# A change to a kernel

A Trainium2 kernel in Tile. Each change is traced through the code before it is run; then its result is given, and at the end why.

## The inputs

From the reference program:

~~~python
D_MODEL = 1024
BATCH = 1
SEQ = 256
DEPTH = 2
GRID_W = 64
CTX_LEN = 256
EPS = 1e-6
N_DIR = 2
D_CONV = D_MODEL // 4
D_MLSTM = D_MODEL // 2
D_LRU = D_MODEL // 4
D_MIX = D_CONV + D_MLSTM + D_LRU
CONV_WIDTH = 31
MLSTM_HEADS = 4
MLSTM_HD = D_MLSTM // MLSTM_HEADS
MLSTM_CHUNK = 128
LRU_HEADS = 4
LRU_BW = D_LRU // LRU_HEADS
LRU_CONV_WIDTH = 4
LRU_C = 8.0
SPLITS = (D_CONV, D_CONV, D_MLSTM, D_MLSTM, D_MLSTM, D_MLSTM,
          N_DIR * MLSTM_HEADS, N_DIR * MLSTM_HEADS, D_LRU, D_LRU)
IN_COLS = sum(SPLITS)
N_GROUPS = 4
EXPERTS_PER_GROUP = 4
N_EXPERTS = N_GROUPS * EXPERTS_PER_GROUP
TOP_K = 2
D_EXPERT = 512
kernel_name = 'hybrid_conv_mlstm_rglru_hmoe_dit'
~~~

The reference program's inputs, by name, type and shape:

~~~text
x: float32 [1, 256, 1024]
c: float32 [1, 1024]
ctx: float32 [1, 256, 1024]
c_ctx: float32 [1024]
w_mod: float32 [2, 1024, 6144]
b_mod: float32 [2, 6144]
norm1_g: float32 [2, 1024]
norm2_g: float32 [2, 1024]
w_in: float32 [2, 1024, 3088]
conv_w: float32 [2, 31, 256]
conv_b: float32 [2, 256]
conv_ln_g: float32 [2, 256]
conv_ln_b: float32 [2, 256]
mlstm_b_i: float32 [2, 2, 4]
mlstm_b_f: float32 [2, 2, 4]
mlstm_norm_g: float32 [2, 512]
lru_conv_w: float32 [2, 2, 4, 256]
lru_conv_b: float32 [2, 2, 256]
lru_w_a: float32 [2, 2, 4, 64, 64]
lru_b_a: float32 [2, 2, 256]
lru_w_x: float32 [2, 2, 4, 64, 64]
lru_b_x: float32 [2, 2, 256]
lru_lambda: float32 [2, 2, 256]
w_out: float32 [2, 1024, 1024]
w_rg: float32 [2, 1024, 4]
b_rg: float32 [2, 4]
w_re: float32 [2, 1024, 16]
b_re: float32 [2, 16]
w_gate: float32 [2, 16, 1024, 512]
w_up: float32 [2, 16, 1024, 512]
w_down: float32 [2, 16, 512, 1024]
final_g: float32 [1024]
~~~

## The kernel

This version passes the check below. Parts that the changes do not touch are left out, as marked.

~~~python
from contextlib import ExitStack
import concourse.bass as bass
import concourse.tile as tile
from concourse import mybir
from concourse._compat import with_exitstack
F32 = mybir.dt.float32
F32R = mybir.dt.float32r
I32 = mybir.dt.int32
AF = mybir.ActivationFunctionType
OP = mybir.AluOpType
AX = mybir.AxisListType
P = 128
D = 1024
KC = 8
NE = 16
EPS = 1e-6
BIG = 1e30
DH = 128
NTAP = 31
C_IDENT, C_MB0, C_MB1, C_TRI0, C_TRI1, C_STRICT, C_IOTA = [128 * i for i in range(7)]
C_MISC = 128 * 7
NCONST = C_MISC + 32
RING = 7
OVER = 6
RING2 = (1, 1)
ORDER = [4 * g + j for j in range(4) for g in (0, 2, 1, 3)]
@with_exitstack
def hybrid_kernel(ctx, tc, x, c, cx, c_ctx, w_mod, b_mod, norm1_g, norm2_g, w_in, conv_w, conv_b, conv_ln_g,
                  conv_ln_b, mlstm_b_i, mlstm_b_f, mlstm_norm_g, lru_conv_w, lru_conv_b, lru_w_a, lru_b_a,
                  lru_w_x, lru_b_x, lru_lambda, w_out, w_rg, b_rg, w_re, b_re, w_gate, w_up, w_down, final_g,
                  consts, out, dbg=None):
    nc = tc.nc
    V, S, G, T = nc.vector, nc.scalar, nc.gpsimd, nc.tensor
    keep = ctx.enter_context(tc.tile_pool(name="keep", bufs=1))
    ring = ctx.enter_context(tc.tile_pool(name="ring", bufs=RING))
    dram = ctx.enter_context(tc.tile_pool(name="dram", bufs=1, space=bass.MemoryType.DRAM))
    box = {}
    def show(name, ap):
        if dbg is not None and name in dbg:
            nc.sync.dma_start(dbg[name], ap)
    Yd = dram.tile([NE, P, D], F32, name="Yd", tag="Yd")
    cnt = [0]
    def bank(shape=(P, 512)):
        cnt[0] += 1
        return box["ps"].tile(list(shape), F32, tag="ps", name=f"ps{cnt[0]}", bufs=box["nps"])
    def kt(shape, dt=F32, name=None, tag=None, bufs=1):
        return keep.tile(list(shape), dt, name=name, tag=tag or name, bufs=bufs)
    blob = kt([P, NCONST], name="blob")
    nc.scalar.dma_start(blob[:, 0:P], consts[:, 0:P])
    ident = blob[:, C_IDENT:C_IDENT + P]
    maskb = [blob[:, C_MB0:C_MB0 + P], blob[:, C_MB1:C_MB1 + P]]
    tri = [blob[:, C_TRI0:C_TRI0 + P], blob[:, C_TRI1:C_TRI1 + P]]
# ... lines 53 to 58 left out
    def halves(a):
        return a[0].rearrange("(i p) d -> p i d", p=P)
    def hload(a, name, tag, pool=None):
        t = (pool or keep).tile([P, 2, D], F32, name=name, tag=tag, bufs=1)
        nc.sync.dma_start(t, halves(a))
        return t
    def pair(tag, name, dt=F32):
        return [kt([P, 4, 512], dt, name=f"{name}{h}", tag=f"{tag}{h}") for h in "ab"]
    ones = kt([P, P], name="ones")
    V.memset(ones, 1.0)
    def rows(a, s, **kw):
        return a.rearrange(s, **kw)
# ... lines 71 to 82 left out
    col = {}
    rtall = kt([P, 4, P], name="rtall", tag="uLa")
    rts = []
    for gi, grp in enumerate(groups):
        rt = rtall[:, gi]
        o = 0
        for name, ap in grp:
# ... lines 90 to 92 left out
            o += n
        rts.append((rt, o))
        if gi == 1:
            nc.scalar.dma_start(blob[:, P:], consts[:, P:])
    def columns(gi):
        rt, o = rts[gi]
        pc = kt([P, o], name=f"pc{gi}")
        ps = bank()
        T.transpose(ps[:, :o], rt[:o, :], ident[:o, :o])
        V.tensor_copy(pc, ps[:, :o])
        for name, _ in groups[gi]:
            _, o0, n = col[name]
            col[name] = pc[:, o0:o0 + n]
    cS = kt([P, KC, 32], name="cS")
    V.memset(cS, 0.0)
    cwh = kt([P, 2 * NTAP * 2], name="cwh")
# ... lines 109 to 111 left out
    def first_columns():
        columns(0)
        S.activation(cS[:, :, 0], col["c"], AF.Silu)
        S.activation(cS[:, :, 1], col["cc"], AF.Silu)
    def other_columns():
# ... lines 117 to 124 left out
        V.tensor_scalar(lt, lam, -1.0, 0.0, op0=OP.mult, op1=OP.max)
        V.scalar_tensor_tensor(lsp, lam, -1.0, lam, op0=OP.mult, op1=OP.min)
        S.activation(lsp, lsp, AF.Exp)
        S.activation(lsp, lsp, AF.Ln, bias=onec)
        V.tensor_tensor(lsp, lsp, lt, op=OP.add)
        V.tensor_scalar(scol, lsp, -4.0, None, op0=OP.mult)
        V.tensor_scalar(snh, lsp, 2.0, None, op0=OP.mult)
    bif, brt = [], []
    for l in range(2):
        t = kt([P, 16], name=f"bif{l}")
        nc.scalar.dma_start(t[:, 0:8], mlstm_b_i[l].rearrange("d h -> (d h)").partition_broadcast(P))
        nc.scalar.dma_start(t[:, 8:16], mlstm_b_f[l].rearrange("d h -> (d h)").partition_broadcast(P))
        bif.append(t)
        t = kt([P, 20], name=f"brt{l}")
        nc.scalar.dma_start(t[:, 0:4], b_rg[l].partition_broadcast(P))
        nc.scalar.dma_start(t[:, 4:20], b_re[l].partition_broadcast(P))
        brt.append(t)
    modc = [kt([P, 48, 2], name=f"modc{l}") for l in range(2)]
    s1 = [kt([P, KC, 2], name=f"s1_{l}") for l in range(2)]
    s2 = [kt([P, KC, 2], name=f"s2_{l}") for l in range(2)]
    wn = [0]
    def wtile(src, shape, pool=None):
        wn[0] += 1
        t = (pool or ring).tile(list(shape), F32, tag="w", name=f"w{wn[0]}")
        nc.sync.dma_start(t, src)
        return t
    def split(eng, hi, lo, raw):
        S.copy(hi, raw)
        eng.tensor_tensor(lo, raw, hi.bitcast(F32), op=OP.subtract)
    def wsplit(w, a):
        raw = wcols(w, a)
        wn[0] += 1
        hi, lo = [ring.tile([P, KC, 256], F32R, tag="w", name=f"w{wn[0]}{p}") for p in "hl"]
        for hf in range(2):
            sl = slice(4 * hf, 4 * hf + 4)
            split((V, G)[hf], hi[:, sl], lo[:, sl], raw[:, sl])
        return hi, lo
    def wcols(w, a, n=256):
        return wtile(w[:, a:a + n].rearrange("(k p) f -> p k f", p=P), [P, KC, n])
    def mod_mm(l, q, tmp):
        ps = bank()
        for hf in range(2):
            w = wcols(w_mod[l], q * 512 + hf * 256)
            for k in range(KC):
                j = k % 4
                T.matmul(ps[32 * j:32 * j + 32, hf * 256:hf * 256 + 256], cS[:, k, :], w[:, k, :],
                         start=(k < 4), stop=(k >= 4))
        mp = tmp.tile([P, 512], F32, tag="t2", name=f"mp{l}_{q}")
        S.copy(mp, ps)
        return mp
    def mod_fin(l, q, mp):
        ps2 = bank([P, 4, P])
        for f in range(4):
            T.transpose(ps2[:, f, :], mp[:, f * P:f * P + P], ident)
        mc = modc[l][:, 4 * q:4 * q + 4, :]
        V.tensor_reduce(mc, ps2.rearrange("p f (j m) -> p f m j", m=32)[:, :, 0:2, :], axis=AX.X, op=OP.add)
        b = col[f"bm{l}"][:, 4 * q:4 * q + 4]
        V.tensor_tensor(mc, mc, b.unsqueeze(2).to_broadcast([P, 4, 2]), op=OP.add)
    def mod_pair(l, q, tmp):
        mod_fin(l, q, mod_mm(l, q, tmp))
    def mod_scale(dst, l, ch, g):
        for m in range(2):
            V.scalar_tensor_tensor(dst[l][:, :, m], modc[l][:, 8 * ch:8 * ch + 8, m], 1.0,
                                   col[g][:, 8 * l:8 * l + 8], op0=OP.add, op1=OP.mult)
    def gate_rows(l, ch, pool, tag, ms, bufs=1):
        g = {}
        for m in ms:
            t = pool.tile([P, D], F32, tag=tag, name=f"gr{l}_{ch}_{m}", bufs=bufs)
            for hf in range(2):
                ps = bank()
                for f in range(4):
                    k = 8 * ch + 4 * hf + f
                    T.transpose(ps[:, f * P:f * P + P], modc[l][:, k, m:m + 1].to_broadcast([P, P]), ident)
                S.copy(t[:, hf * 512:hf * 512 + 512], ps)
            g[m] = t
        return g
    def rstd_of(src, tmp, tag="t4"):
        cnt[0] += 1
        ss = tmp.tile([P, 4], F32, tag="sm", name=f"ss{cnt[0]}")
        junk = tmp.tile([P, D], F32, tag=tag, name=f"jk{cnt[0]}")
        S.activation(junk, src, AF.Square, accum_out=ss[:, 0:1])
        V.tensor_scalar(ss[:, 1:2], ss[:, 0:1], 1.0 / D, EPS, op0=OP.mult, op1=OP.add)
        G.tensor_tensor(ss[:, 2:3], ss[:, 1:2], mhalf[:, 0:1], op=OP.pow)
        return ss[:, 2:3], junk
    def norm_nat(h, tmp, tag="t4"):
        xs = []
        for i in range(2):
            r, xn = rstd_of(h[:, i, :], tmp, tag)
            V.tensor_scalar(xn, h[:, i, :], r, None, op0=OP.mult)
            xs.append(xn)
        return xs
    def norm_T(xs, m, l, sc, ch, dst, lo, c0, perm, tmp):
        for kp in range(4):
            ps = bank([P, 2, 2, P])
            for kk in range(2):
                k = 2 * kp + kk
                for i in range(2):
                    T.transpose(ps[:, kk, i, :], xs[i][:, k * P:k * P + P], ident)
            k2 = slice(2 * (kp % 2), 2 * (kp % 2) + 2)
            d = dst[kp // 2][:, k2, c0:c0 + 256]
            if lo is None:
                raw = d
            else:
                cnt[0] += 1
                raw = tmp.tile([P, 2, 256], F32, "t2", f"un{cnt[0]}")
            for kk in range(2):
                k = 2 * kp + kk
                o = raw[:, kk]
                src = ps[:, kk].rearrange("p i t -> p (i t)")
                if perm:
                    o = o.rearrange("p (w r) -> p r w", r=4)
                    src = src.rearrange("p (r w) -> p r w", r=4)
                if kk == 0:
                    S.activation(o, src, AF.Identity, bias=modc[l][:, 8 * ch + k, m:m + 1],
                                 scale=sc[l][:, k, m:m + 1])
                else:
                    V.tensor_scalar(o, src, sc[l][:, k, m:m + 1], modc[l][:, 8 * ch + k, m:m + 1],
                                    op0=OP.mult, op1=OP.add)
            if lo is not None:
                split(V, d, lo[kp // 2][:, k2, c0:c0 + 256], raw)
    def thin1(w, srcs, nt, tmp, name):
        ps = bank()
        n = nt * P
        for si, src in enumerate(srcs):
            for k in range(KC):
                j = k % 4
                T.matmul(ps[32 * j:32 * j + 32, :n], w[:, k, :], src[k // 4][:, k % 4, :n],
                         start=(si == 0 and k < 4), stop=(si == len(srcs) - 1 and k >= 4))
        sb = tmp.tile([P, 512], F32, tag="t2", name=f"{name}s")
        S.copy(sb[:, :n], ps[:, :n])
        return sb
    def thin2(sb, nt):
        ps2 = bank([P, 4, P])
        for i in range(nt):
            T.transpose(ps2[:, i, :], sb[:, i * P:i * P + P], ident)
        return ps2.rearrange("p i (j m) -> p i m j", m=32)[:, 0:nt]
    def mixer(l, hs, fill):
        last = l == 1
        nseq = 1 if last else 2
        NO = 256 * nseq
        nto = 2 * nseq
        with tc.tile_pool(name=f"mx{l}", bufs=1, reuse_waits="tile") as mx, \
                tc.tile_pool(name=f"mp{l}", bufs=1, space=bass.MemoryType.PSUM, reuse_waits="tile") as mps:
            box["ps"], box["nps"] = mps, 8
            NB = {"t2": 4, "t4": 4, "q4": 6, "sm": 4}
            class tmp:
                @staticmethod
                def tile(shape, dt, tag, name, bufs=None):
                    return mx.tile(list(shape), dt, tag=tag, name=name, bufs=bufs or NB[tag])
            def t4(name, shape):
                return tmp.tile(shape, F32, "t4", f"{name}{l}")
            def q4(name, shape):
                return tmp.tile(shape, F32, "q4", f"{name}{l}")
            def t2(name, shape=(P, 512)):
                return tmp.tile(shape, F32, "t2", f"{name}{l}")
            def sm(name, shape, dt=F32, tag=None):
                return mx.tile(list(shape), dt, name=f"{name}{l}", tag=tag or name)
            def pump(n=1):
                for _ in range(n):
                    late = box.pop("late", None)
                    if fill:
                        box["late"] = fill.pop(0)(tmp)
                    if late:
                        late()
            if l == 0:
                first_columns()
                mp0 = mod_mm(0, 0, tmp)
                hs = [hload(x, "xl", "hl"), hload(cx, "xc", "B", mx)]
                other_columns()
                mod_fin(0, 0, mp0)
                mod_pair(0, 1, tmp)
            xs = [norm_nat(h, tmp) for h in hs]
            if l == 0:
                mod_pair(0, 2, tmp)
                mod_pair(0, 3, tmp)
                mod_scale(s1, 0, 1, "n1")
            uh = pair("uT", f"uh{l}", F32R)
            ul = pair("uL", f"ul{l}", F32R)
            for m in range(2):
                norm_T(xs[m], m, l, s1, 0, uh, ul, 256 * m, last and m == 0, tmp)
            def U(u, k):
                return u[k // 4][:, k % 4, :]
            def zT(w, c0, n):
                ps = bank()
                hi, lo = w
                j = 0
                for a, b in ((hi, uh), (lo, uh), (hi, ul)):
                    for k in range(KC):
                        T.matmul(ps[:, :n], a[:, k, c0:c0 + P], U(b, k)[:, :n], start=(j == 0), stop=(j == 3 * KC - 1))
                        j += 1
                return ps
            def znat(ws, i):
                ps = bank()
                for hp, (hi, lo) in enumerate(ws):
                    j = 0
                    for a, b in ((hi, uh), (lo, uh), (hi, ul)):
                        for k in range(KC):
                            T.matmul(ps[:, 256 * hp:256 * hp + 256], U(b, k)[:, i * P:i * P + P], a[:, k, :],
                                     start=(j == 0), stop=(j == 3 * KC - 1))
                            j += 1
                return ps
# ... lines 326 to 338 left out
            AB = sm("AB", [P, 4, 64])
# ... lines 340 to 345 left out
            LT = sm("LT", [64, 4])
# ... lines 347 to 354 left out
            def gates1():
                gt["s"] = thin1(w16, [[t.bitcast(F32) for t in u] for u in (uh, ul)], 4, tmp, f"g{l}")
            def gates2():
                pg = thin2(gt["s"], 4)
                V.tensor_reduce(ig, pg[:, :, 0:16, :], axis=AX.X, op=OP.add)
                V.tensor_tensor(ig, ig, bif[l][:, None, :].to_broadcast([P, 4, 16]), op=OP.add)
                V.tensor_scalar(fm, ig[:, :, 8:16], 0.0, None, op0=OP.min)
                V.scalar_tensor_tensor(fe, ig[:, :, 8:16], -1.0, ig[:, :, 8:16], op0=OP.mult, op1=OP.min)
                S.activation(fe, fe, AF.Exp)
                S.activation(fe, fe, AF.Ln, bias=onec)
                for d in range(2):
                    V.tensor_tensor(Lf[:, :, 32 * d:32 * d + 4], fm[:, :, 4 * d:4 * d + 4],
                                    fe[:, :, 4 * d:4 * d + 4], op=OP.subtract)
# ... lines 368 to 381 left out
            def gates4():
                AT = t2("AT", (64, 4, P))
# ... lines 384 to 387 left out
                MT = t2("MT", (64, 4, P))
# ... lines 389 to 400 left out
            def gates5():
                pmn = bank([P, 4, 64])
                for i in range(4):
                    T.transpose(pmn[:, i, :], gt["MT"][:, i, :], ident[:64, :64])
                for d in range(2):
                    V.tensor_copy(Mn[:, :, 4 * d:4 * d + 4], pmn[:, :, 32 * d:32 * d + 4])
                V.tensor_tensor(emt, Mn, Bn, op=OP.add)
                S.activation(emt, emt, AF.Exp, scale=-1.0)
# ... lines 409 to 488 left out
            for ch in range(2):
                for j in range(NTAP):
# ... lines 491 to 495 left out
                    else:
                        V.scalar_tensor_tensor(acc[:, ch], src, wcol, acc[:, ch], op0=OP.mult, op1=OP.add)
            wr = kt([P, KC, 32], name=f"wr{l}", tag="wr")
            G.memset(wr, 0.0)
            nc.sync.dma_start(wr[:, :, 0:4], w_rg[l].rearrange("(k p) e -> p k e", p=P))
            nc.sync.dma_start(wr[:, :, 4:20], w_re[l].rearrange("(k p) e -> p k e", p=P))
            box["wr"] = wr
            STs = {}
            def st_tile(i):
                pS = bank([P, 4, P])
                for hd in range(4):
                    T.matmul(pS[:, hd, :], kT[:, hd, i * P:i * P + P], qT[:, hd, i * P:i * P + P],
                             start=True, stop=True)
                STs[i] = tmp.tile([P, 4, P], F32, "st", f"st{l}_{i}", 2)
                S.copy(STs[i], pS)
# ... lines 511 to 517 left out
            def chunk_a(n):
# ... lines 519 to 521 left out
                for d in range(2):
# ... lines 523 to 525 left out
                    for hd in range(4):
                        T.transpose(pM[:, hd, :], Mn[:, i, 4 * d + hd:4 * d + hd + 1].to_broadcast([P, P]), ident)
                    e = P - 1 if d == 0 else 0
                    nx = tmp.tile([P, 16], F32, "nx", f"nx{l}_{n}_{d}", 6)
# ... lines 530 to 533 left out
                    if n < 3:
# ... lines 535 to 542 left out
                        for hd in range(4):
                            T.transpose(pk[:, hd, :], kT[:, hd, i * P:i * P + P], ident)
                        for hd in range(4):
                            S.activation(kw[:, hd, :], pk[:, hd, :], AF.Copy, scale=nx[:, 8 + hd:9 + hd])
                    if outp:
                        X = X2_[:, d]
# ... lines 549 to 560 left out
            def chunk_b(n):
                for d in range(2):
                    i, outp, nx, kw, X, qs = ch_[n, d]
                    Cd = Cs[d]
                    if outp:
                        dn = tmp.tile([P, 8], F32, "dn", f"dn{l}_{n}_{d}", 4)
                        nums = []
                        for hp in range(2):
# ... lines 569 to 574 left out
                            V.tensor_copy(dn[:, 2 * hp:2 * hp + 2], pN[:, :, 128])
                            nums.append(pN)
                    if n < 3:
                        for hp in range(2):
# ... lines 579 to 601 left out
            if l == 0:
                z = q4("zero", [P, D])
                G.memset(z, 0.0)
                for e in range(0, NE, 2):
                    for ee in range(2):
                        nc.sync.dma_start(Yd[e + ee, 64:P, :], z[64 * ee:64 * ee + 64, :])
            wvs = [wsplit(w_in[l], 1536 + 256 * hp) for hp in range(2)]
            def v_tile(i):
                ps = znat(wvs, i)
                S.copy(va[:, i, :, 0:P], ps.rearrange("p (h e) -> p h e", h=4))
# ... lines 612 to 618 left out
            v_tile(3)
            pump()
            chunk_b(0)
            v_tile(0)
# ... lines 623 to 626 left out
            v_tile(1)
            pump()
            xnat = t4("xnat", [P, nto, 256])
            bst = sm("bst", [P, 4, 6])
            bag = sm("bag", [P, 4, 4])
            def ln_in():
                for i in range(nto):
                    ps = bank([P, 2, P])
                    for ch in range(2):
                        T.transpose(ps[:, ch, :], acc[:, ch].rearrange("p s t -> p (s t)")[:, i * P:i * P + P], ident)
                    flat = ps.rearrange("p c e -> p (c e)")
                    V.bn_stats(bst[:, i, :], flat)
                    V.bn_aggr(bag[:, i, 0:2], bst[:, i, :])
                    V.tensor_scalar(bag[:, i, 2:3], bag[:, i, 1:2], EPS, None, op0=OP.add)
                    G.tensor_tensor(bag[:, i, 3:4], bag[:, i, 2:3], mhalf[:, 0:1], op=OP.pow)
                    V.tensor_scalar(xnat[:, i, :], flat, bag[:, i, 0:1], bag[:, i, 3:4], op0=OP.subtract, op1=OP.mult)
            def unperm(t, *src):
                if last:
                    return (t.rearrange("p (r w) -> p w r", r=4),
                            *(a.rearrange("p (w r) -> p w r", r=4) for a in src))
                return (t, *src)
            def ln_out():
                for ch in range(2):
                    ps = bank()
                    for i in range(nto):
                        T.transpose(ps[:, i * P:i * P + P], xnat[:, i, ch * P:ch * P + P], ident)
                    ci = slice(2 * l + ch, 2 * l + ch + 1)
                    y, th = t2(f"y{ch}"), t2(f"th{ch}")
                    S.activation(th[:, :NO], ps[:, :NO], AF.Tanh, scale=halfs["lg"][:, ci], bias=halfs["lb"][:, ci])
                    S.activation(y[:, :NO], ps[:, :NO], AF.Identity, scale=halfs["lg"][:, ci], bias=halfs["lb"][:, ci])
                    m = t2(f"mc{ch}")
                    o, a, b = unperm(m[:, :NO], th[:, :NO], y[:, :NO])
                    V.scalar_tensor_tensor(o, a, 1.0, b, op0=OP.add, op1=OP.mult)
# ... lines 660 to 663 left out
            def lru_gate(ch):
                ps = zT(wgl, ch * P, NO)
                g1, g2 = t2(f"g1{ch}"), t2(f"g2{ch}")
                S.copy(g1[:, :NO], ps[:, :NO])
                G.tensor_tensor(g2[:, :NO], g1[:, :NO], g1[:, :NO], op=OP.mult)
                G.tensor_tensor(g2[:, :NO], g2[:, :NO], g1[:, :NO], op=OP.mult)
                V.scalar_tensor_tensor(g2[:, :NO], g2[:, :NO], 0.044715, g1[:, :NO], op0=OP.mult, op1=OP.add)
                S.activation(g2[:, :NO], g2[:, :NO], AF.Tanh, scale=0.7978845608028654)
                V.scalar_tensor_tensor(g1[:, :NO], g2[:, :NO], 1.0, g1[:, :NO], op0=OP.add, op1=OP.mult)
                m = t2(f"ml{ch}")
                o, a, b = unperm(m[:, :NO], rh[:, ch, :], g1[:, :NO])
                V.scalar_tensor_tensor(o, a, 0.5, b, op0=OP.mult, op1=OP.mult)
                split(V, mixOh[:, 2 + ch, :], mixOl[:, 2 + ch, :], m[:, :NO])
# ... lines 677 to 683 left out
            def o_tile(i):
                ps = znat(wos, i)
                ogs[i] = og = t2(f"og{i}")
                S.activation(og, ps, AF.Tanh, scale=0.5)
                V.scalar_tensor_tensor(og, og, 1.0, ngh, op0=OP.add, op1=OP.mult)
            def fin_a(i):
                mst = tmp.tile([P, 4, 6], F32, "mst", f"mst{l}_{i}", 2)
                mag = tmp.tile([P, 4, 4], F32, "mag", f"mag{l}_{i}", 2)
# ... lines 692 to 701 left out
            def fin_b(i):
                ps = bank([P, 4, P])
                for hd in range(4):
                    T.transpose(ps[:, hd, :], hacc[:, i, hd * P:hd * P + P], ident)
                if last:
                    hi, lo = (m.rearrange("p h (r w) -> p h w r", r=4)[:, :, 32 * i:32 * i + 32, :]
                              for m in (mixM[0], mixM[1]))
                    src = ps.rearrange("p h (w r) -> p h w r", r=4)
                    for hd in range(4):
                        split(V, hi[:, hd], lo[:, hd], src[:, hd])
                else:
                    split(V, mixM[0][:, i], mixM[1][:, i], ps)
# ... lines 714 to 718 left out
            else:
                mixM[0] = sm("mixMh", [P, nto, 4, P], F32R, tag="C")
                mixM[1] = kt([P, nto, 4, P], F32R, name=f"mixMl{l}", tag="hl")
            ot = (0, 1) if last else (2, 3, 0, 1)
            for n, i in enumerate(ot):
                o_tile(i)
                fin_a(i)
                if n == 0:
                    ln_out()
                if n > 0:
                    fin_b(ot[n - 1])
            pump(100)
            mod_scale(s2, l, 4, "n2")
            fin_b(ot[-1])
# ... lines 733 to 735 left out
            def MX(p, k, i):
                if 2 <= k < 6:
                    return mixM[p][:, k - 2, i * P:i * P + P] if last else mixM[p][:, i, k - 2, :]
                return (mixOh, mixOl)[p][:, k % 4, i * P:i * P + P]
            def w_o(qd, ip):
# ... lines 741 to 744 left out
                for i in range(2):
                    j = 0
                    for a, p in ((hi, 0), (lo, 0), (hi, 1)):
                        for k in kord:
                            T.matmul(ps[:, i, :], MX(p, k, 2 * ip + i), a[:, k, :], start=(j == 0),
                                     stop=(j == 3 * KC - 1))
                            j += 1
                yt = t2(f"yt{qd}{ip}", (P, 2, 256))
                V.tensor_tensor(yt, ps, gr[ip][:, None, 256 * qd:256 * qd + 256].to_broadcast([P, 2, 256]),
                                op=OP.mult)
# ... lines 755 to 760 left out
            else:
                hs = [hload(x, "hl", "uLa"), hload(cx, "hc", "uLb")]
                for qd, ip in ((0, 1), (1, 1), (0, 0), (1, 0), (2, 1), (2, 0), (3, 1), (3, 0)):
                    w_o(qd, ip)
            for m, h in enumerate(hs):
                show(f"h{m}_a{l}", h)
        return hs
    def moe(l, hs, fill):
        last = l == 1
        NT = 2 if last else 4
        NTOK = NT * P
        with tc.tile_pool(name=f"mo{l}", bufs=1, reuse_waits="tile") as mo, \
                tc.tile_pool(name=f"op{l}", bufs=1, space=bass.MemoryType.PSUM, reuse_waits="tile") as ops:
            box["ps"], box["nps"] = ops, 6
            NB = {"t2": 3, "t4": 2, "gr": NT // 2, "sm": 4, "t8": 2}
            def mt(name, shape, dt=F32, tag=None, bufs=1):
                return mo.tile(list(shape), dt, name=f"{name}{l}", tag=tag or name, bufs=bufs)
            class tmp:
                @staticmethod
                def tile(shape, dt, tag, name, bufs=None):
                    return mo.tile(list(shape), dt, tag=tag, name=name, bufs=bufs or NB[tag])
            ne = [-1]
            slots = ["r"] * RING + ["m"] * RING2[l] + (["hl", "uTa", "uTb"], ["uLa", "uLb", "uTa", "uTb"])[l]
            def ewt(src, shape):
                wn[0] += 1
                ne[0] += 1
                kind = slots[ne[0] % len(slots)]
                if kind == "r":
                    t = ring.tile(list(shape), F32, tag="w", name=f"w{wn[0]}")
                elif kind == "m":
                    t = mo.tile(list(shape), F32, tag="w2", name=f"w{wn[0]}", bufs=RING2[l])
                else:
                    t = kt(shape, name=f"w{wn[0]}", tag=kind)
                nc.sync.dma_start(t, src)
                return t
            vT = pair("uT", f"vT{l}")
            for mm in range(NT // 2 - 1, -1, -1):
                norm_T(norm_nat(hs[mm], tmp, ("t4", "gr")[mm]), mm, l, s2, 3, vT, None, 256 * mm, False, tmp)
            pl = thin2(thin1(box["wr"], [vT], NT, tmp, f"r{l}"), NT)
            lg = mt("lg", [P, NT, 20])
            V.tensor_reduce(lg, pl[:, :, 0:20, :], axis=AX.X, op=OP.add)
            V.tensor_tensor(lg, lg, brt[l][:, None, :].to_broadcast([P, NT, 20]), op=OP.add)
            d4 = desc4[:, None, :].to_broadcast([P, NT, 4])
            def bc(t, n=4):
                return t.unsqueeze(2).to_broadcast([P, NT, n])
            m4 = [mt(f"m4_{j}", [P, NT, 4]) for j in range(6)]
            m1 = [mt(f"m1_{j}", [P, NT]) for j in range(8)]
            def first_max(src, oh, mx_):
                V.tensor_reduce(mx_, src, axis=AX.X, op=OP.max)
                V.tensor_tensor(oh, src, bc(mx_), op=OP.is_ge)
                V.tensor_tensor(oh, oh, d4, op=OP.mult)
                V.tensor_reduce(m1[7], oh, axis=AX.X, op=OP.max)
                V.tensor_tensor(oh, oh, bc(m1[7]), op=OP.is_equal)
# ... lines 814 to 841 left out
            AA = mt("AA", [P, NT, NE])
            V.tensor_tensor(AA, A1, A2, op=OP.add)
            vh = mt("vh", [P, NT, D], F32R)
            vl = mt("vl", [P, NT, D], F32R)
            for i in range(NT):
                for hf in range(2):
                    ps = bank()
                    for f in range(4):
                        T.transpose(ps[:, f * P:f * P + P], vT[hf][:, f, i * P:i * P + P], ident)
                    sl = slice(512 * hf, 512 * hf + 512)
                    S.copy(vh[:, i, sl], ps)
                    V.tensor_tensor(vl[:, i, sl], ps, vh[:, i, sl].bitcast(F32), op=OP.subtract)
            AAf = AA.rearrange("p i e -> p (i e)")
            pp = bank([P, 2, NT, NE])
            T.matmul(pp[:, 0].rearrange("p i e -> p (i e)"), strict, AAf, start=True, stop=True)
            T.matmul(pp[:, 1].rearrange("p i e -> p (i e)"), ones, AAf, start=True, stop=True)
            run = mt("run", [P, NT, NE])
            pos = mt("pos", [P, NT, NE])
            V.tensor_copy(run[:, 0, :], pp[:, 1, 0, :])
            for i in range(1, NT):
                V.tensor_tensor(run[:, i, :], run[:, i - 1, :], pp[:, 1, i, :], op=OP.add)
            V.tensor_copy(pos[:, 0, :], pp[:, 0, 0, :])
            V.tensor_tensor(pos[:, 1:, :], run[:, 0:NT - 1, :], pp[:, 0, 1:, :], op=OP.add)
            pm1 = mt("pm1", [P, NT, NE])
            V.scalar_tensor_tensor(pm1, pos, 1.0, AA, op0=OP.add, op1=OP.mult)
            cnti = mt("cnti", [P, NE + 1], I32)
            cntf = mt("cntf", [P, NE + 1])
            V.tensor_copy(cntf[:, 0:NE], run[:, NT - 1, :])
            V.tensor_reduce(cntf[:, NE:NE + 1], cntf[:, 0:NE], axis=AX.X, op=OP.max)
            V.tensor_copy(cnti, cntf)
            fits = mt("fits", [P, NT, NE])
            V.tensor_scalar(fits, pos, float(P) - 0.5, None, op0=OP.is_lt)
            row = mt("row", [P, NT, NE])
            V.tensor_tensor(row, pos, fits, op=OP.mult)
            V.tensor_tensor(row, row, ebase[:, None, :].to_broadcast([P, NT, NE]), op=OP.add)
            rowf = mt("rowf", [P, 2, NT])
            rowi = mt("rowi", [P, 2, NT], I32)
            wsel = mt("wsel", [P, 2, NT])
            Wt = mt("Wt", [P, NT, NE])
            wtmp = mt("wtmp", [P, NT, NE])
            for cc, (A, w) in enumerate(((A1, w1), (A2, w2))):
                V.tensor_tensor(wtmp, A, row, op=OP.mult)
                V.tensor_reduce(rowf[:, cc, :], wtmp, axis=AX.X, op=OP.add)
                V.tensor_tensor(wtmp, A, bc(w, NE), op=OP.mult)
                if cc == 0:
                    V.tensor_copy(Wt, wtmp)
# ... lines 888 to 894 left out
            X2 = ops.tile([P, 512], F32, name=f"X2_{l}", tag="X2")
            Y2 = ops.tile([P, 512], F32, name=f"Y2_{l}", tag="Y2")
# ... lines 897 to 899 left out
            def onehot(pr):
                P2 = tmp.tile([P, NT, 256], F32R, "t4", f"P2_{l}_{pr}")
                for j in range(2):
                    e = ORDER[2 * pr + j]
                    for i in range(NT):
                        V.tensor_scalar(P2[:, i, j * P:j * P + P], iota1, pm1[:, i, e:e + 1], None, op0=OP.is_equal)
                XT = tmp.tile([P, KC, 256], F32, "t8", f"XT{l}_{pr}")
                st[pr] = XT, P2
            def gather(pr, cp):
                XT, P2 = st[pr]
                ps = bank([P, 2, 256])
                for cc in range(2):
                    k = 2 * cp + cc
                    n = 0
                    for i in range(NT):
                        for v in (vh, vl):
                            T.matmul(ps[:, cc, :], v[:, i, k * P:k * P + P], P2[:, i, :], start=(n == 0),
                                     stop=(n == 2 * NT - 1))
                            n += 1
                if cp % 2 == 0:
                    S.copy(XT[:, 2 * cp:2 * cp + 2, :], ps)
                else:
                    V.tensor_copy(XT[:, 2 * cp:2 * cp + 2, :], ps)
            def load_w(e):
                ws = [None] * 4
                for hf in range(2):
                    for g, w in enumerate((w_gate, w_up)):
                        ws[2 * g + hf] = ewt(w[l, e, 512 * hf:512 * hf + 512, :].rearrange("(k p) f -> p k f", p=P),
                                             [P, 4, 512])
                for hf in range(2):
                    ws.append(ewt(w_down[l, e, 256 * hf:256 * hf + 256, :].rearrange("(k p) f -> p k f", p=P),
                                  [P, 2, D]))
                return ws
            def gu(x, b, ps, ws):
                XT = st[x // 2][0]
                c0 = (x % 2) * P + (0, 64, 96)[b]
                w, q = (64, 512) if b == 0 else (32, 256)
                o0 = 256 if b == 2 else 0
                for k in range(KC):
                    for t in range(P // w):
                        g, f0 = (t, 0) if b == 0 else (t // 2, 256 * (t % 2))
                        T.matmul(ps[w * t:w * t + w, o0:o0 + q], XT[:, k, c0:c0 + w],
                                 ws[2 * g + k // 4][:, k % 4, f0:f0 + q], start=(k == 0), stop=(k == KC - 1))
            def evac(x, b, ps):
                gs = tmp.tile([P, 512], F32, "t2", f"gs{l}_{x}_{b}")
                S.copy(gs, ps)
                return gs
            def act(x, b, gs):
                pt = bank([P, 4, P])
                for f in range(4):
                    T.transpose(pt[:, f, :], gs[:, f * P:f * P + P], ident)
                sg = tmp.tile([P, 4, 64], F32, "sg", f"sg{l}_{x}_{b}", 2)
                hT = tmp.tile([P, 4, 64], F32, "hT", f"hT{l}_{x}_{b}", 3)
                S.activation(sg, pt[:, :, 0:64], AF.Silu)
                V.tensor_tensor(hT, sg, pt[:, :, 64:128], op=OP.mult)
                return hT
            def down(b, hT, ps, ws):
                w, q = (64, 512) if b == 0 else (32, 256)
                o0 = 256 if b == 2 else 0
                for k in range(4):
                    if b == 0:
                        hk = hT[:, k, :]
                    else:
                        hk = hT[:, 2 * (b - 1) + k % 2, 32 * (k // 2):32 * (k // 2) + 32]
                    for t in range(P // w):
                        T.matmul(ps[w * t:w * t + w, o0:o0 + q], hk, ws[4 + k // 2][:, k % 2, q * t:q * t + q],
                                 start=(k == 0), stop=(k == 3))
            def store(x, b, ps, n_s):
                e = ORDER[x]
                Y = tmp.tile([P, 512], F32, "Y", f"Y{l}_{x}_{b}", 3)
                if b == 0:
                    S.copy(Y, ps)
                    nc.scalar.dma_start(Yd[e, 0:64, :].rearrange("s (h f) -> h s f", f=512), Y)
                else:
                    V.tensor_copy(Y, ps)
                    for c in range(2):
                        s0 = 64 + 32 * c
                        nc.scalar.dma_start(Yd[e, s0:s0 + 32, :].rearrange("s (h f) -> h s f", f=256),
                                            Y[:, 256 * c:256 * c + 256], cond=(n_s > s0))
            def overflow():
                n_any = nc.values_load(cnti[0:1, NE:NE + 1], min_val=0, max_val=NTOK)
                with tc.If(n_any > P):
                    cw = mt("cw", [P, NT, NE + 1])
                    cw2 = mt("cw2", [P, NT, NE])
                    V.memset(cw, 0.0)
                    vT = pair("uT", f"vTo{l}")
                    for i in range(NT):
                        for hf in range(2):
                            vn = tmp.tile([P, 512], F32, "t2", f"vn{i}{hf}")
                            sl = slice(512 * hf, 512 * hf + 512)
                            V.tensor_tensor(vn, vh[:, i, sl].bitcast(F32), vl[:, i, sl].bitcast(F32), op=OP.add)
                            ps = bank([P, 4, P])
                            for f in range(4):
                                T.transpose(ps[:, f, :], vn[:, f * P:f * P + P], ident)
                            V.tensor_copy(vT[hf][:, :, i * P:i * P + P], ps)
                    V.scalar_tensor_tensor(cw[:, :, 0:NE], pm1, float(P) + 0.5, Wt, op0=OP.is_gt, op1=OP.mult)
                    with tc.For_i(0, NE, 1) as ei:
                        def lw(w, a, b, shape):
                            src = w[l][bass.ds(ei, 1), a:b, :].rearrange("o (k p) f -> p (o k) f", p=P)
                            wn[0] += 1
                            t = ring.tile(shape, F32, tag="w", name=f"w{wn[0]}")
                            nc.sync.dma_start(t, src)
                            return t
                        g = [lw(w_gate, 512 * q, 512 * q + 512, [P, 4, 512]) for q in range(2)]
                        u = [lw(w_up, 512 * q, 512 * q + 512, [P, 4, 512]) for q in range(2)]
                        dn = [lw(w_down, 256 * q, 256 * q + 256, [P, 2, D]) for q in range(2)]
                        for i in range(NT):
                            pgu = [bank(), bank()]
                            for w, ps in zip((g, u), pgu):
                                for k in range(KC):
                                    T.matmul(ps, vT[k // 4][:, k % 4, i * P:i * P + P], w[k // 4][:, k % 4, :], start=(k == 0),
                                             stop=(k == KC - 1))
                            fh = mo.tile([P, 512], F32, tag="t2", name=f"fh{i}", bufs=3)
                            S.activation(fh, pgu[0], AF.Silu)
                            V.tensor_tensor(fh, fh, pgu[1], op=OP.mult)
                            V.tensor_scalar(fh, fh, cw[:, i, 0:1], None, op0=OP.mult)
                            pt = bank()
                            for f in range(4):
                                T.transpose(pt[:, f * P:f * P + P], fh[:, f * P:f * P + P], ident)
                            ht = mo.tile([P, 512], F32, tag="t2", name=f"ft{i}", bufs=3)
                            V.tensor_copy(ht, pt)
                            hh = hs[i // 2][:, i % 2, :]
                            for hf in range(2):
                                py = bank()
                                for k in range(4):
                                    T.matmul(py, ht[:, k * P:k * P + P], dn[k // 2][:, k % 2, 512 * hf:512 * hf + 512],
                                             start=(k == 0), stop=(k == 3))
                                yt = mo.tile([P, 512], F32, tag="t2", name=f"fy{i}{hf}", bufs=3)
                                sl = slice(512 * hf, 512 * hf + 512)
                                V.tensor_tensor(yt, py, gr[i // 2][:, sl], op=OP.mult)
                                V.tensor_tensor(hh[:, sl], hh[:, sl], yt, op=OP.add)
                        V.tensor_copy(cw2, cw[:, :, 1:NE + 1])
                        V.tensor_copy(cw[:, :, 0:NE], cw2)
            onehot(0)
            for cp in range(4):
                gather(0, cp)
            for x in range(NE):
                e = ORDER[x]
                ws = load_w(e)
                pr = x // 2 + 1
                more = pr < NE // 2
                if more and x % 2 == 0:
                    onehot(pr)
                n_e = T.value_load(cnti[0:1, e:e + 1], min_val=0, max_val=NTOK)
                n_s = nc.values_load(cnti[0:1, e:e + 1], engines=(mybir.EngineType.Activation,), min_val=0,
                                     max_val=NTOK)
                pa = bank()
                gu(x, 0, pa, ws)
                ga = evac(x, 0, pa)
                with tc.If(n_e > 64):
                    gu(x, 1, X2, ws)
                    with tc.If(n_e > 96):
                        gu(x, 2, X2, ws)
                gb = evac(x, 1, X2)
                if more:
                    gather(pr, 2 * (x % 2))
                hA = act(x, 0, ga)
                hB = act(x, 1, gb)
                if more:
                    gather(pr, 2 * (x % 2) + 1)
                py = bank()
                down(0, hA, py, ws)
                store(x, 0, py, n_s)
                with tc.If(n_e > 64):
                    down(1, hB, Y2, ws)
                    with tc.If(n_e > 96):
                        down(2, hB, Y2, ws)
                store(x, 1, Y2, n_s)
                if x == OVER:
                    gr = gate_rows(l, 5, mo, "gr", (0,) if last else (0, 1), NT // 2)
                    overflow()
            Yf = Yd.rearrange("e s d -> (e s) d")
            while fill:
                pend = fill.pop(0)(tmp)
                pend()
            ys = []
            for i in range(NT):
                y = tmp.tile([P, 2, D], F32, "t8", f"yl{l}_{i}") if i < 2 else \
                    kt([P, 2, D], name=f"yl{l}_{i}", tag=f"uT{'ab'[i - 2]}")
                ys.append(y)
                for cc in range(2):
                    G.indirect_dma_start(out=y[:, cc, :], out_offset=None, in_=Yf,
                                         in_offset=bass.IndirectOffsetOnAxis(ap=rowi[:, cc, i:i + 1], axis=0),
                                         bounds_check=NE * P - 1, oob_is_err=False)
            hn = [hs[0]] if last else [kt([P, 2, D], name="hn", tag="hl"), hs[1]]
            for i in range(NT):
                h, y = hs[i // 2][:, i % 2, :], ys[i]
                S.activation(y[:, 0, :], y[:, 0, :], AF.Copy, scale=wsel[:, 0, i:i + 1])
                for hf in range(2):
                    sl = slice(512 * hf, 512 * hf + 512)
                    V.scalar_tensor_tensor(y[:, 0, sl], y[:, 1, sl], wsel[:, 1, i:i + 1], y[:, 0, sl],
                                           op0=OP.mult, op1=OP.add)
                    V.tensor_tensor(y[:, 0, sl], y[:, 0, sl], gr[i // 2][:, sl], op=OP.mult)
                    G.tensor_tensor(hn[i // 2][:, i % 2, sl], h[:, sl], y[:, 0, sl], op=OP.add)
            hs = hn
            for mm, h in enumerate(hs):
                show(f"h{mm}_b{l}", h)
            if last:
                fg = tmp.tile([P, D], F32, "t4", "fg")
# ... lines 1099 to 1104 left out
    def mod_late(l, q, tmp):
        mp = mod_mm(l, q, tmp)
        def fin():
            mod_fin(l, q, mp)
            if (l, q) == (1, 3):
                mod_scale(s1, 1, 1, "n1")
        return fin
# ... lines 1112 to 1117 left out
_INS = ['x', 'c', 'ctx', 'c_ctx', 'w_mod', 'b_mod', 'norm1_g', 'norm2_g', 'w_in', 'conv_w', 'conv_b', 'conv_ln_g',
        'conv_ln_b', 'mlstm_b_i', 'mlstm_b_f', 'mlstm_norm_g', 'lru_conv_w', 'lru_conv_b', 'lru_w_a', 'lru_b_a',
        'lru_w_x', 'lru_b_x', 'lru_lambda', 'w_out', 'w_rg', 'b_rg', 'w_re', 'b_re', 'w_gate', 'w_up', 'w_down',
        'final_g']
_OUTS = [((1, 256, 1024), 'float32')]
# ... lines 1123 to 1139 left out
def kernel(**inputs):
# ... lines 1141 to 1147 left out
    for name in _INS + ['consts']:
        a = _constants() if name == 'consts' else _np.ascontiguousarray(inputs[name])
        arrays[f"in_{name}_dram"] = a
        args.append(nc.dram_tensor(f"in_{name}_dram", a.shape, _mybir.dt.from_np(a.dtype), kind="ExternalInput").ap())
    for i, (shape, dtype) in enumerate(_OUTS):
        dt = _mybir.dt.from_np(_np.dtype(dtype))
        args.append(nc.dram_tensor(f"out_{i}_dram", shape, dt, kind="ExternalOutput").ap())
    with _tile.TileContext(nc) as tc:
        hybrid_kernel(tc, *args)
    r = _run(nc, [arrays], core_ids=[0])
    got = tuple(r.results[0][f"out_{i}_dram"] for i in range(len(_OUTS)))
    return got[0]
~~~

## The check

Each version is built for the chip and then run in the instruction-level simulator with its race detector on. The run must end, and the outputs must be finite and agree with the reference within bounds. A version can fail by a data race, a semaphore race, a deadlock, NaN or inf, wrong values, a read of memory that it has not written, or a refusal by the build. The simulator fills memory that was never written with NaN and refuses most reads of bytes that still belong to an earlier tile. Tile gives a tile its slot at its first write; tiles of one tag take their slots in the order in which the code first writes them, while other ready work may be reordered; a deadlock over slots is found when the kernel is built. The race detector takes semaphore waits and drains, with what follows from them, as order. Queue order serves between TensorE's matmuls and transposes, except in the row-tile case below; on another engine it does not order a compute instruction's write after an earlier compute instruction's read, whatever the distance. It also counts as data races, when nothing orders them, two engines on one PSUM bank and 32-partition quadrant, reads included; two matmuls from different row tiles of one tiling mode into one bank and quadrant; and two Pool instructions in which different Q7 cores both read or both write the same 16 partitions, the cores being counted from each operand's start partition. A wait on an engine's compute instruction covers its earlier compute instructions. Most reads of SBUF or PSUM bytes last written under another tensor's name are refused, padding included.

## Change 1, to the kernel above

~~~diff
--- before.py
+++ after.py
@@ -920,16 +920,22 @@
                     S.copy(XT[:, 2 * cp:2 * cp + 2, :], ps)
                 else:
                     V.tensor_copy(XT[:, 2 * cp:2 * cp + 2, :], ps)
-            def load_w(e):
-                ws = [None] * 4
-                for hf in range(2):
-                    for g, w in enumerate((w_gate, w_up)):
-                        ws[2 * g + hf] = ewt(w[l, e, 512 * hf:512 * hf + 512, :].rearrange("(k p) f -> p k f", p=P),
-                                             [P, 4, 512])
-                for hf in range(2):
-                    ws.append(ewt(w_down[l, e, 256 * hf:256 * hf + 256, :].rearrange("(k p) f -> p k f", p=P),
-                                  [P, 2, D]))
-                return ws
+            wt = []
+            def ahead(done):
+                while len(wt) < min(6 * NE, 6 * done + len(slots)):
+                    x, j = divmod(len(wt), 6)
+                    e = ORDER[x]
+                    if j < 4:
+                        w, hf = (w_gate, w_up)[j % 2], j // 2
+                        src = w[l, e, 512 * hf:512 * hf + 512, :].rearrange("(k p) f -> p k f", p=P)
+                        wt.append(ewt(src, [P, 4, 512]))
+                    else:
+                        hf = j - 4
+                        src = w_down[l, e, 256 * hf:256 * hf + 256, :].rearrange("(k p) f -> p k f", p=P)
+                        wt.append(ewt(src, [P, 2, D]))
+            def load_w(x):
+                g0, u0, g1, u1, d0, d1 = wt[6 * x:6 * x + 6]
+                return [g0, g1, u0, u1, d0, d1]
             def gu(x, b, ps, ws):
                 XT = st[x // 2][0]
                 c0 = (x % 2) * P + (0, 64, 96)[b]
@@ -1030,12 +1036,13 @@
                                 V.tensor_tensor(hh[:, sl], hh[:, sl], yt, op=OP.add)
                         V.tensor_copy(cw2, cw[:, :, 1:NE + 1])
                         V.tensor_copy(cw[:, :, 0:NE], cw2)
+            ahead(0)
             onehot(0)
             for cp in range(4):
                 gather(0, cp)
             for x in range(NE):
                 e = ORDER[x]
-                ws = load_w(e)
+                ws = load_w(x)
                 pr = x // 2 + 1
                 more = pr < NE // 2
                 if more and x % 2 == 0:
@@ -1065,6 +1072,7 @@
                     with tc.If(n_e > 96):
                         down(2, hB, Y2, ws)
                 store(x, 1, Y2, n_s)
+                ahead(x + 1)
                 if x == OVER:
                     gr = gate_rows(l, 5, mo, "gr", (0,) if last else (0, 1), NT // 2)
                     overflow()
~~~

### Trace

1. The diff, hunk by hunk.
 - Hunk 1 replaces `load_w(e)`, which issued six `ewt` loads per expert, with a list `wt`, a function `ahead(done)` that issues loads until `len(wt)` reaches `min(6 * NE, 6 * done + len(slots))`, and `load_w(x)`, which only picks six tiles. It touches tags `w` (pool `ring`, 7 bufs), `w2` (1 buf) and the `keep` tags `hl`, `uTa`, `uTb` (layer 0) or `uLa`, `uLb`, `uTa`, `uTb` (layer 1).
 - Hunk 2 adds `ahead(0)` before `onehot(0)` and turns `load_w(e)` into `load_w(x)`.
 - Hunk 3 adds `ahead(x + 1)` after `store(x, 1, Y2, n_s)` and before `if x == OVER:`.

2. Index order of the tiles. Old: `ws[2 * g + hf]` gives [g0, g1, u0, u1], then d0, d1. New: j = 0..3 gives `(w_gate, w_up)[j % 2]` and `hf = j // 2`, so the issue order is g0, u0, g1, u1; then j = 4, 5 give d0, d1. `g0, u0, g1, u1, d0, d1 = wt[6 * x:6 * x + 6]` returned as `[g0, g1, u0, u1, d0, d1]` matches what `gu` reads through `ws[2 * g + k // 4]` and `down` through `ws[4 + k // 2]`. `e = ORDER[x]` is used on both sides. Shapes are the same: [P, 4, 512] and [P, 2, D], each 8 KiB per partition. The names `x`, `e`, `w` inside `ahead` are local, so the loop's `x` is untouched. Wrong values from an index mix-up are ruled out.

3. Are the tiles present when picked? Layer 0: `slots` has 7 + 1 + 3 = 11 entries. `ahead(0)` issues tiles 0..10; x = 0 picks 0..5. `ahead(1)` raises the count to 17; x = 1 picks 6..11. At x = 15, `ahead(15)` was capped at min(96, 101) = 96, and 90..95 are picked. Layer 1 has 7 + 1 + 4 = 12 entries: 12, 18, and so on. No short slice arises.

4. Slot reuse in the plain trips. Tile n uses slot n mod 11, whose former holder is tile n − 11. `ahead(done)` issues at most tile 6·done + 10, whose former holder is 6·done − 1, the last tile of expert done − 1. Its readers, `gu` and `down` including the conditional ones, are all written above the call. So in trips without further users of these tags, each reuse waits only on readers earlier in the code. That is sound.

5. Are the extra tags free at `ahead(0)`? In layer 0 `hl` last held `mixMl0`, read by `w_o` in the mixer; part of `w_o` is left out, but its use ends in the mixer. `uTa`/`uTb` hold `vT`, last read by the transposes that fill `vh` and `vl`, written above. `hs` sits in `uLa`/`uLb`, which layer 0 does not list. In layer 1 `hs[0]` sits in `hl`, which layer 1 does not list. These loads wait for the releases of the earlier holders, all with readers earlier in the code.

6. Other users of these tags inside the loop. `gate_rows` uses `gr` and `ps` only. `overflow()` uses two: `vT = pair("uT", f"vTo{l}")`, which is tags `uTa` and `uTb` with `bufs=1`, and `lw`, whose `ring.tile(shape, F32, tag="w", ...)` needs six ring slots at once (two g, two u, two dn). It runs at x == 6.

7. State at that point, layer 0. At x = 6 the new line `ahead(x + 1)` is `ahead(7)`: the target is 42 + 11 = 53. Before it `len(wt)` was 36 + 11 = 47, so tiles 47..52 are issued. The live, still unread tiles are 42..52, eleven of them:
 - 42 mod 11 = 9: `uTa`; 43: `uTb`;
 - 44..50: slots 0..6, all seven ring buffers;
 - 51: `w2`; 52: `hl`.
 Tiles 42..47 belong to expert 7 and 48..52 to expert 8. Every one is read only by `gu` and `down` at x = 7 and x = 8, which come after `overflow()` in the code.

8. Question: can the first write of `vTo` get its slot? `V.tensor_copy(vT[hf][:, :, i * P:i * P + P], ps)` inside `with tc.If(n_any > P):` is the first write of `vTo0a`. It needs the one `uTa` slot, held by tile 42 (g0 of expert 7). That slot is released after `gu(7, ...)`, including `gu(x, 1, X2, ws)` in a later `tc.If`. Likewise `lw`'s first ring tile needs one of seven slots held by tiles 44..50.

9. Could the scheduler move expert 7's work ahead of the overflow block to free those slots? `gu(7, 0, pa, ws)` writes `pa = bank()`, tag `ps`. The block also takes banks of tag `ps`, in code before this `pa`. Tiles of one tag are first written in code order, so `pa` of x = 7 cannot be written until the block's banks have been. The block is scheduled as one unit, and it cannot go ahead without `uTa` and the ring. So the block waits for `gu(7)`, and `gu(7)` waits for the block: a cycle.

10. Does the condition matter? That the run-time count may never exceed 128 does not help: slots are given when the kernel is built, and the block is traced either way.

11. Before the change: at x = 6 the six tiles 36..41 were the newest loads, all read by expert 6 above `overflow()`; expert 7's loads were written after it. So the passing code had no unread holder there, and moving the loads above it is what creates the cycle. Layer 1 repeats it: `ahead(7)` reaches 54; tiles 42..53 fill all twelve slots, `uTa` and `uTb` included.

12. Other places. The `fill` loop after the last expert uses ring tiles through `mod_late`, but by then all 96 tiles have been read. `hn` in `hl` and the `y` tiles in `uTa`/`uTb` come later too. No new tag or size is added, so space is unchanged, and each load is a plain sync-queue copy into SBUF.

13. Weighing. The indices and plain reuse hold up; the one fault is the prefetch placed above `overflow()`. It is met on every schedule, while slots are assigned, before any simulated instruction. The forecast is a deadlock over slots, found at the build.

Verdict before the run: it deadlocks (chance of passing: 4 in 100).

### Result

The version deadlocked.

~~~text
DeadlockException: Deadlock detected!
Tile P2_0_6_5899 (needed by I-5900, InstTensorScalarPtr from kernel.py::905) is waiting for a slot of tag 't4' of pool 'mo0' (bufs=2); all of that tag's slots are held by P2_0_4_4674, P2_0_5_5445.
Tile vTo0a_4950 (needed by I-4946, BassTileConditionalBlock from kernel.py::987) is waiting for a slot of tag 'uTa' of pool 'keep' (bufs=1); all of that tag's slots are held by w99_4664.
Tile w125_5671 (needed by I-5672, InstDMACopy from kernel.py::794) is waiting for a slot of tag 'w2' of pool 'mo0' (bufs=1); all of that tag's slots are held by w108_4902.
Tile w126_5673 (needed by I-5674, InstDMACopy from kernel.py::794) is waiting for a slot of tag 'hl' of pool 'keep' (bufs=1); all of that tag's slots are held by w109_4904.
If the tiles on a line above must be live at the same time, raise bufs= for their tag or give some of them another tag.
  line 1163, in kernel: with _tile.TileContext(nc) as tc:
~~~

## Trying a fix

Steps 7 to 9 found it: `w99_4664` is tile 42, holding `uTa` against `vTo0a_4950`; `w108` and `w109` are tiles 51 and 52. Because `ahead(6)` already issues 42 to 46, moving `ahead(7)` alone fails; loads must also stop at 42 until `overflow()` is written.

~~~diff
--- before.py
+++ after.py
@@ -923,5 +923,6 @@
             wt = []
             def ahead(done):
-                while len(wt) < min(6 * NE, 6 * done + len(slots)):
+                end = 6 * NE if done > OVER else 6 * (OVER + 1)
+                while len(wt) < min(end, 6 * done + len(slots)):
                     x, j = divmod(len(wt), 6)
                     e = ORDER[x]
@@ -1073,8 +1074,8 @@
                         down(2, hB, Y2, ws)
                 store(x, 1, Y2, n_s)
-                ahead(x + 1)
                 if x == OVER:
                     gr = gate_rows(l, 5, mo, "gr", (0,) if last else (0, 1), NT // 2)
                     overflow()
+                ahead(x + 1)
             Yf = Yd.rearrange("e s d -> (e s) d")
             while fill:
~~~

With the cap, only tiles 0 to 41 precede `overflow()`, and all their readers do too, so `uTa`, `uTb` and six ring slots come free for the block in both layers. Expert 6 still finds 36 to 41; `ahead(7)` then resumes to 53 or 54. No tile or byte is added. The remaining risk is a second fault of the early loads that the build error hid, which looks small. Chance of passing: 89 in 100.

The patched version passed the check.

The build and the check pass with both parts of the patch, so the cap together with the move cures the fault; the patched version was not run on a chip. That moving `ahead(7)` alone fails is inferred from the code and was not run. The patch gives up placing the loads of tiles 42 to 52 (42 to 53 in layer 1) before `overflow()`, and elsewhere it prefetches as change 1 does. Another tag for `vTo` would still leave the block needing six ring buffers.

## Why change 1 failed

The rule: a tile that needs a slot of a full tag waits until a holder's readers and writers have run. If those readers are written after the waiting block and themselves wait for it, no order exists. That they wait through `bank()` and tag `ps` is likely; the message does not print that link.

Before the change, expert 7's loads were written after `overflow()`, so every earlier holder of these slots had its readers above the block.

On a chip. The build stops while the instructions are being ordered, so no program exists and nothing reaches a chip.

The trace in hindsight. The forecast of a deadlock over slots at the build was right. Steps 7 and 8 decided it. Step 8's ring doubt and step 11's layer 1 repeat were not shown by a run: the message has no line for pool `ring` and names only `mo0` and `keep`. Step 9's link through `ps` is likely, not printed. Step 5's "In layer 1 `hs[0]` sits in `hl`" rests partly on left-out lines of the mixer's last branch.

To carry over. When loads into shared tags are moved earlier to prefetch, list the tiles still unread at every later block or tile that takes slots of the same tags, and check that its slots come free without waiting for readers that themselves wait for it.
